# A change to a kernel

A Trainium2 kernel in raw Bass. Each change is traced through the code before it is run; then its result is given, and at the end why.

## The inputs

From the reference program:

~~~python
D_MODEL = 1024
BATCH = 1
SEQ = 1024
DEPTH = 2
DEC_BATCH = 8
DEC_SEQ = 4
PAST_LEN = 256
PAGE_SIZE = 128
N_MIXERS = 2
N_CONV_LAYERS = (DEPTH + 1) // 2
N_ATTN_LAYERS = DEPTH // 2
N_HEADS = 16
HEAD_DIM = D_MODEL // N_HEADS
CONV_WIDTH = 3
D_FF = 2816
Q_BLOCK = 128
NORM_EPS = 1e-6
SB_BIAS_MEAN = -6.0
kernel_name = "hybrid_shortconv_stickbreaking_convffn_step"
_drawn_inputs = setup_inputs
def setup_inputs(seed: int = 0) -> dict:
    key = jax.random.key(seed)
    ks = jax.random.split(key, 24)
    n_pages = PAST_LEN // PAGE_SIZE
    n_used = DEC_BATCH * n_pages
    n_pool = (5 * n_used + 3) // 4
    nrm = jax.random.normal
    f32 = jnp.float32
    d, w = D_MODEL, CONV_WIDTH
    perm = jax.random.permutation(ks[0], n_pool)[:n_used]
    page_table = perm.reshape(DEC_BATCH, n_pages).astype(jnp.int32)
    return {
        "x_prompt": nrm(ks[1], (BATCH, SEQ, d), f32),
        "x_sample": nrm(ks[2], (DEC_BATCH, DEC_SEQ, d), f32),
        "cache_k": nrm(ks[3], (N_ATTN_LAYERS, n_pool, PAGE_SIZE, N_HEADS, HEAD_DIM), f32),
        "cache_v": nrm(ks[4], (N_ATTN_LAYERS, n_pool, PAGE_SIZE, N_HEADS, HEAD_DIM), f32),
        "state_conv": nrm(ks[5], (N_CONV_LAYERS, DEC_BATCH, w - 1, d), f32),
        "state_ffn": nrm(ks[6], (DEPTH, DEC_BATCH, w - 1, D_FF), f32),
        "page_table": page_table,
        "norm_mix": 1.0 + 0.02 * nrm(ks[7], (DEPTH, d), f32),
        "norm_ffn": 1.0 + 0.02 * nrm(ks[8], (DEPTH, d), f32),
        "norm_final": 1.0 + 0.02 * nrm(ks[9], (d,), f32),
        "w_sc_in": nrm(ks[10], (N_CONV_LAYERS, d, 3 * d), f32) * d ** -0.5,
        "w_sc_dw": nrm(ks[11], (N_CONV_LAYERS, w, d), f32) * w ** -0.5,
        "w_sc_out": nrm(ks[12], (N_CONV_LAYERS, d, d), f32) * d ** -0.5,
        "w_qkv": nrm(ks[13], (N_ATTN_LAYERS, d, 3 * d), f32) * d ** -0.5,
        "w_o": nrm(ks[14], (N_ATTN_LAYERS, d, d), f32) * d ** -0.5,
        "sb_bias": SB_BIAS_MEAN + 0.5 * nrm(ks[19], (N_ATTN_LAYERS, N_HEADS), f32),
        "w_ffn_up": nrm(ks[15], (DEPTH, d, 2 * D_FF), f32) * d ** -0.5,
        "w_ffn_dw": nrm(ks[16], (DEPTH, w, D_FF), f32) * w ** -0.5,
        "b_ffn_dw": 0.01 * nrm(ks[17], (DEPTH, D_FF), f32),
        "w_ffn_down": nrm(ks[18], (DEPTH, D_FF, d), f32) * D_FF ** -0.5,
    }
def setup_inputs(seed=0):
    import zlib
    import numpy as np
    out = dict(_drawn_inputs(seed))
    spreads = {}
    factors = {'norm_final': 8.123,
     'sb_bias': 29.728,
     'b_ffn_dw': 8.0,
     'cache_k': 8.0,
     'cache_v': 8.0,
     'w_o': 8.0}
    for name, (base, spread) in spreads.items():
        noise = np.random.default_rng([zlib.crc32(name.encode()), seed]).standard_normal(out[name].shape)
        drawn = base * np.exp(spread * noise) if base else spread * noise
        out[name] = __import__('jax').numpy.asarray(drawn.astype(out[name].dtype))
    for name, factor in factors.items():
        out[name] = (out[name] * factor).astype(out[name].dtype)
    return out
~~~

## The kernel

This version passes the check below. Parts that the changes do not touch are left out, as marked.

~~~python
import concourse.bass as bass
from concourse import mybir
from contextlib import ExitStack
P = 128
D = 1024
KC = D // P
SEQ = 1024
NB, NT = 8, 4
NS = NB * NT
T = SEQ + NS
TJ = 3
TW = T // TJ
# ... lines 13 to 15 left out
H, DH = 16, 64
PAGES, PG = 2, 128
PAST = PAGES * PG
EPS = 1e-6
MASKED = -1e30
N_SC_IN, N_SC_OUT, N_FFN, N_QKV, N_WO = 3 * KC, KC, 3 * FC, 3 * KC, KC
# ... lines 22 to 24 left out
T_QKV = T_FFN0 + N_FFN
# ... lines 26 to 28 left out
RAW, SPLIT = 2, 3
# ... lines 30 to 34 left out
FULL = {}
FREE = {}
def _count():
    full, free = [0, 0], [0, 0]
    def phase(name, full0, full1, free0=None, free1=None):
        FULL[name] = tuple(full)
        FREE[name] = tuple(free)
        full[0] += full0
        full[1] += full1
        free[0] += full0 if free0 is None else free0
        free[1] += full1 if free1 is None else free1
    phase("norm0", 1, 0)
    phase("sc_in", N_SC_IN // 2, N_SC_IN // 2)
    phase("sc_out", KC // 2, KC // 2)
# ... lines 49 to 55 stand in the diff
    phase("norm4", 1, 0)
_count()
# ... lines 58 to 77 stand in the diff
    f32, f32r, bf16, i32 = mybir.dt.float32, mybir.dt.float32r, mybir.dt.bfloat16, mybir.dt.int32
    ACT, ALU = mybir.ActivationFunctionType, mybir.AluOpType
    ds = bass.ds
    ctx = ExitStack()
    with ctx:
        base = -(-nc.sbuf_base // 64) * 64
        arena = nc.sbuf_usable_end - base
        arena -= arena % 64
        ctx.enter_context(nc.sbuf_tensor("arena", [P, arena // 4], f32))
        top = [base]
        def at(offset, name, shape, dt):
            return nc.alloc_sbuf_tensor_at(name, shape, dt, offset=offset)
        def size(shape, dt):
            n = 1
            for d in shape[1:]:
                n *= d
            return -(-n * (2 if dt == bf16 else 4) // 32) * 32
        def sb(name, shape, dt=f32):
            t = at(top[0], name, shape, dt)
            top[0] += size(shape, dt)
            assert top[0] <= base + arena, name
            return t
        x = sb("x", [P, KC, T])
        h_at = top[0]
        h_hi = sb("h_hi", [P, KC, T], f32r)
        h_lo = sb("h_lo", [P, KC, T], f32r)
# ... lines 104 to 108 left out
        ident = sb("ident", [P, P])
        ident_b = sb("ident_b", [P, P], bf16)
        diag_b = sb("diag_b", [P, P], bf16)
# ... lines 112 to 117 left out
        new_sc = sb("new_sc", [P, KC, (1 + NB) * (CW - 1)])
        bias_h = sb("bias_h", [P, 2, H])
        bias_r = sb("bias_r", [P, 2])
        eps = sb("eps", [P, 1])
        bias_now = [sb(f"bias_now{n}", [P, 1]) for n in range(2)]
        bias_pair = sb("bias_pair", [P, 2, 2])
        page_row = sb("page_row", [1, NB * PAGES], i32)
        rstd = sb("rstd", [P, T])
        overlay = top[0]
        mixed = sb("mixed", [P, KC, T])
        after_mixed = top[0]
        ext = [sb(f"ext{n}", [P, T + CW - 1]) for n in range(2)]
        smp = [sb(f"smp{n}", [P, NB, CW - 1 + NT]) for n in range(2)]
        y = [sb(f"y{n}", [P, T]) for n in range(2)]
        square = [sb(f"square{n}", [P, T]) for n in range(2)]
        total = sb("total", [P, T])
        c_gate = [sb(f"c_gate{n}", [P, T]) for n in range(2)]
        new_ffn = sb("new_ffn", [P, FC, (1 + NB) * (CW - 1)])
        rstd2 = total
        top[0] = overlay
# ... lines 138 to 163 stand in the diff
        keep_s = [sb(f"keep_s{n}", [P, PAST + NS]) for n in range(2)]
# ... lines 165 to 178 stand in the diff
        w_high = sem("w_high")
        w_split = sem("w_split")
        w_used = sem("w_used")
        full = [sem("full0"), sem("full1")]
        taken = [sem("taken0"), sem("taken1")]
# ... lines 184 to 188 left out
        s_o_rows = sem("s_o_rows")
        s_o_turned = sem("s_o_turned")
        y_gained = sem("y_gained")
        y_by_pool = sem("y_by_pool")
        root_made = sem("root_made")
# ... lines 194 to 206 stand in the diff
        h_ready = sem("h_ready")
        smp_full = sem("smp_full")
        tapped = sem("tapped")
        convolved = sem("convolved")
# ... lines 211 to 217 stand in the diff
        beta_done = sem("beta_done")
        keep_done = sem("keep_done")
# ... lines 220 to 227 stand in the diff
        page_ids = sem("page_ids")
        s_set = sem("s_set")
# ... lines 230 to 242 left out
        block = ctx.enter_context(nc.Block())
        @block.sync
        def _(sp):
# ... lines 246 to 258 left out
            sp.dma_start(tap_ffn[:, :, :], taps_ffn).then_inc(consts, 16)
            sp.dma_start(ident[:, :], ident_in).then_inc(consts, 16)
            sp.dma_start(ident_b[:, :], ident_b_in).then_inc(consts, 16)
            sp.dma_start(diag_b[:, :], mask_diag).then_inc(consts, 16)
            for n in range(2, UNROLL):
                load_tile(n, n % RAW)
            sp.dma_start(new_b[:, :, :], mask_new).then_inc(consts, 16)
            sp.dma_start(bias_h[:, 0, :], bias_heads).then_inc(consts, 16)
            sp.dma_start(bias_r[:, 0:1], bias_rows).then_inc(consts, 16)
            sp.dma_start(st_ffn[:, :, :, :], state_ffn).then_inc(state_loaded, 16)
            early = T_WO + SPLIT + 1
            assert early % UNROLL == 0
            with sp.Fori(1, early // UNROLL) as i:
# ... lines 272 to 278 stand in the diff
                        return sp.value_load(page_row[0:1, ds(i * 8 + n * PAGES + g, 1)],
                                             min_val=0, max_val=cache_k.shape[0] - 1)
                    ids = [page(n, g) for n in (2 * pair, 2 * pair + 1) for g in range(PAGES)]
                    sp.wait_ge(s_scored, i * 2 + (pair + 1))
                    for n in (2 * pair, 2 * pair + 1):
                        for g in range(PAGES):
                            sp.dma_start(page_k[n][:, :, g, :],
                                         cache_k[ds(ids[n % 2 * PAGES + g], 1), :, :, :].rearrange("o p c t -> p (o c) t")).then_inc(page_k_in[n], 16)
                    sp.wait_ge(s_full, i * 2 + (pair + 1))
                    for n in (2 * pair, 2 * pair + 1):
                        for g in range(PAGES):
                            sp.dma_start(page_v[n][:, g, :],
                                         cache_v[ds(ids[n % 2 * PAGES + g], 1), :, :].rearrange("o p n -> p (o n)")).then_inc(page_v_in[n], 16)
# ... lines 292 to 298 left out
        def _(pool):
# ... lines 300 to 313 left out
            for j in range(TJ):
                block = slice(j * TW, (j + 1) * TW)
# ... lines 316 to 322 left out
        def _(pe):
            def three(o, w, c0, hi, lo, first, last, counts=False):
                mm = nc.tensor.matmul(o, w_hi[w][:, c0:c0 + P], hi, start=first, stop=False)
                if counts:
                    mm.then_inc(w_used, 1)
                nc.tensor.matmul(o, w_hi[w][:, c0:c0 + P], lo, start=False, stop=False)
                return nc.tensor.matmul(o, w_lo[w][:, c0:c0 + P], hi, start=False, stop=last)
            def norm_sum(name, nth):
                pe.wait_ge(summed, KC * (nth + 1))
                pe.wait_ge(taken[0], FREE[name][0] + 1)
                for j in range(TJ):
                    mm = nc.tensor.matmul(out[0][:, j, 0:TW], mean[:, :], total[:, j * TW:(j + 1) * TW],
                                          start=True, stop=True)
                mm.then_inc(full[0], 1)
            def linear(tile, ring, s, fill, h_base=None, midway=None):
                pe.wait_ge(w_split, tile + (RAW + 1))
                pe.wait_ge(taken[s], fill + 1)
                for k in range(KC):
                    if h_base is not None:
                        pe.wait_ge(h_ready, h_base + k + 1)
                    for j in range(TJ):
                        mm = three(out[s][:, j, 0:TW], ring, k * P, h_hi[:, k, j * TW:(j + 1) * TW],
                                   h_lo[:, k, j * TW:(j + 1) * TW], k == 0, k == KC - 1,
                                   k == j == 0)
                    if k == 2 and midway is not None:
                        midway()
                mm.then_inc(full[s], 1)
# ... lines 350 to 361 left out
            def down(tile, ring0, k0, name, trip, slot, group, early_release):
# ... lines 363 to 366 left out
                for f, kk in order:
# ... lines 368 to 373 left out
                    for j in range(TJ):
                        mm = three(out[s][:, j, 0:TW], (ring0 + kk) % SPLIT, f * P,
# ... lines 376 to 394 left out
            def sc_in(trip, first):
                for n in range(6):
                    s = (n + 1) % 2
                    linear(trip * 6 + n, n % SPLIT, s, trip * 3 + (FREE["sc_in"][s] + n // 2),
                           H_SC_IN if first and n == 0 else None)
                    if first and n == 0:
                        norm_sum("norm0", 0)
            sc_in(0, True)
            with pe.Fori(1, KC // 2) as i:
# ... lines 404 to 477 stand in the diff
            def sample_scores(bp):
                pe.wait_ge(s_set, bp + 1)
                bank_s = out[1][:, bp % 2, :]
                for b in range(2):
                    slot, rows = 2 * (bp % 2) + b, slice(64 * b, 64 * b + 64)
# ... lines 483 to 499 left out
            def sample_values(bp):
# ... lines 501 to 506 left out
                for b in range(2):
                    slot, rows = 2 * (bp % 2) + b, slice(64 * b, 64 * b + 64)
                    pe.wait_ge(page_v_in[slot], (bp // 2 + 1) * 32)
                    for half in range(2):
                        for g in range(PAGES):
                            mm = nc.tensor.matmul(out[0][rows, half, :], w_ts[:, g, rows],
# ... lines 513 to 515 left out
            def sample_out(bp):
                pe.wait_ge(s_o_rows, bp + 1)
                pe.wait_ge(s_out, bp + 1)
                for c in range(KC):
                    mm = nc.tensor.transpose(score[1][:, c * P:(c + 1) * P], o_rows[:, c * P:(c + 1) * P], ident[:, :])
# ... lines 521 to 536 left out
        def _(act):
            def act_op(o, i, func=ACT.Copy, **kw):
                return nc.scalar.activation(o, i, func, **kw)
# ... lines 540 to 647 left out
            with act.Fori(0, KC // 2) as i:
                for n in range(2):
# ... lines 650 to 656 left out
                    act.wait_ge(taken[s], i * 3 + (FREE["sc_in"][s] + (k + 1) // 2 + 2))
# ... lines 658 to 661 left out
            act.wait_ge(full[0], FULL["sc_out"][0])
            act.wait_ge(taken[1], FREE["sc_out"][1] + 1)
            split_mixed(lambda: act.wait_ge(taken[0], FREE["sc_out"][0] + 1))
            norm(1, "sc_out", 0, False)
            act.preload_act_table(ACT.Silu)
            ffn(0)
            norm(2, "ffn0", FFN_OUT - KC, False)
# ... lines 669 to 721 stand in the diff
                act_op(beta_s[bp % 2][:, :], z, ACT.Sigmoid, bias=bias_r[:, 0:1]).then_inc(s_beta, 1)
# ... lines 723 to 729 stand in the diff
                    sample_sigmoids(bp + 1)
                sample_rows(bp)
# ... lines 732 to 737 left out
            for j in range(TJ):
                act.wait_ge(y_made, Y_BY_DVE * (j + 1))
                act.wait_ge(y_by_pool, (KC - Y_BY_DVE) * (j + 1))
# ... lines 741 to 747 stand in the diff
            for s in range(2):
# ... lines 749 to 755 stand in the diff
            V.memset(mean[:, :], 1.0 / D).then_inc(made, 1)
            V.memset(eps[:, :], EPS).then_inc(made, 1)
            for n in range(2):
                V.memset(ext[n][:, 0:CW - 1], 0.0).then_inc(made, 1)
            def wide(t):
                return t.rearrange("p (a b) -> p a b", a=TJ)
            def norm(nth, add, h_first):
                def low(f):
                    dve.wait_ge(h_high, H_BASE[nth] + f + 1)
                    V.scalar_tensor_tensor(h_lo[:, f, :], x[:, f, :], gain[:, nth, f:f + 1],
                                           h_hi[:, f, :].bitcast(f32), ALU.mult, ALU.subtract).then_inc(h_ready, 1)
# ... lines 767 to 806 left out
            def conv(m, par, tap):
# ... lines 808 to 812 left out
                for n in range(1, CW):
# ... lines 814 to 820 left out
                    last = V.scalar_tensor_tensor(r, q[:, :, n:n + NT], tap(n), r, ALU.mult, ALU.add)
# ... lines 822 to 870 left out
            with dve.Fori(0, KC // 2) as i:
                for n in range(2):
# ... lines 873 to 884 left out
                    dve.wait_ge(taken[s], i * 3 + (FREE["sc_in"][s] + k // 2 + 2))
# ... lines 886 to 889 left out
                    V.tensor_tensor(y[n][:, :], y[n][:, :], rstd[:, :], ALU.mult).then_inc(y_scaled, 1)
                    dve.wait_ge(y_scaled, m + 1)
                    dve.wait_ge(full[s], i * 3 + (FULL["sc_in"][s] + k // 2 + 1))
                    V.tensor_tensor(mixed[:, ds(m, 1), :].rearrange("p o (a b) -> p (o a) b", a=TJ),
                                    y[n][:, :].rearrange("p (a b) -> p a b", a=TJ), result(s),
                                    ALU.mult).then_inc(taken[s], 1)
            split_mixed(H_SC_OUT)
# ... lines 897 to 945 stand in the diff
            def sample_q(bp):
                if bp >= 2:
                    dve.wait_ge(s_scored, bp + 1)
                for h in range(2):
                    rows = slice(DH * h, DH * h + DH)
# ... lines 951 to 955 left out
            def sample_weigh(bp):
# ... lines 957 to 960 left out
                n, w, back = PAST + NS, beta_s[bp % 2], keep_s[bp % 2][:, PAST + NS - 1:0:-1]
# ... lines 962 to 968 left out
            def sample_take(bp):
                dve.wait_ge(s_o_turned, bp + 1)
                for h in range(2):
                    rows = slice(DH * h, DH * h + DH)
# ... lines 973 to 990 left out
            sample_take(NB // 2 - 1)
            for n in range(2):
# ... lines 993 to 998 stand in the diff
            for j in range(TJ):
                block = slice(j * TW, (j + 1) * TW)
                dve.wait_ge(root_made, j + 1)
                V.reciprocal(rstd[:, block], total[:, block]).then_inc(rstd_made, 1)
                dve.wait_ge(rstd_made, 4 + j + 1)
                for f in range(Y_BY_DVE):
                    if j == 0:
                        dve.wait_ge(y_gained, f + 1)
                    V.tensor_tensor(y_rows[:, f, block], y_rows[:, f, block], rstd[:, block], ALU.mult).then_inc(y_made, 1)
def kernel(**inputs):
# ... lines 1009 to 1013 left out
    def by_features(v):
        v = v.reshape(v.shape[:-1] + (v.shape[-1] // P, P))
        return np.moveaxis(np.moveaxis(v, -1, 0), -1, 1)
    def tiles(w, order):
        k, n = w.shape
        t = w.reshape(k // P, P, n // P, P).transpose(2, 1, 0, 3).reshape(n // P, P, k)
        return t[order]
# ... lines 1021 to 1027 stand in the diff
        down = a["w_ffn_down"][layer].reshape(FC, P, D)
        rows = [up[0:4]]
        for g in range(1, PAIRS):
            rows += [up[4 * g:4 * g + 4], down[2 * g - 2:2 * g]]
        return rows + [down[FC - 2:]]
# ... lines 1033 to 1045 left out
    arrays = {
# ... lines 1047 to 1054 left out
        "bias_rows": np.tile(np.repeat(a["sb_bias"].reshape(H), NT), 2).reshape(P, 1),
# ... lines 1056 to 1076 left out
    k_p, k_s = by_tokens(got["k_out"])
    v_p, v_s = by_tokens(got["v_out"])
# ... lines 1079 to 1088 left out
~~~

## The check

Each version is built for the chip and then run in the instruction-level simulator with its race detector on. The run must end, and the outputs must be finite and agree with the reference within bounds. A version can fail by a data race, a semaphore race, a deadlock, NaN or inf, wrong values, a read of memory that it has not written, or a refusal by the build. The simulator fills memory that was never written with NaN and refuses most reads of bytes that still belong to an earlier tile.

## Change 1, to the kernel above

~~~diff
--- before.py
+++ after.py
@@ -49,7 +49,7 @@
     phase("norm1", 1, 0)
     phase("ffn0", FFN_OUT // 2, FFN_OUT // 2)
     phase("norm2", 1, 0)
-    phase("qkv", 2 * KC, KC, 3 * KC, 2 * KC)
+    phase("qkv", 0, 0)
     phase("wo", KC // 2, KC // 2)
     phase("norm3", 1, 0)
     phase("ffn1", FFN_OUT // 2, FFN_OUT // 2)
@@ -58,20 +58,34 @@
 M_SC, M_FFN = 0, (KC, KC + FC)
 H_SC_IN, H_SC_OUT, H_FFN0, H_QKV, H_WO, H_FFN1 = (KC * n for n in range(6))
 QT = SEQ // P
-TILE_ORDER = [QT - 1 - n for n in range(QT)]
-STEPS = [(i, h) for i in TILE_ORDER for h in range(2)]
-UNITS = [(j, first, min(4, i + 1 - first)) for j, (i, h) in enumerate(STEPS) for first in range(0, i + 1, 4)]
-BY_ACT = [STEPS[j][0] >= 4 and first == 0 for j, first, n in UNITS]
-N_STEPS, N_UNITS = len(STEPS), len(UNITS)
-W_T = 4
-AHEAD = W_T - 1
+STEPS = QT
+TILE = [QT - 1 - s for s in range(STEPS)]
+WIDTH = [P * (i + 1) for i in TILE]
+WIDE = [i >= 4 for i in TILE]
+N_WIDE = sum(WIDE)
+CHUNKS = 3 * TJ
+PER_HEAD = 2 * STEPS
+PER_TURN = 2 * (STEPS + N_WIDE)
+PER_SECOND = 2 * N_WIDE
+PER_VALUES = STEPS + N_WIDE
+TURN_0, VALUES_0, FIRST_0, OUT_0 = 4, 5, 1, 1
+def blocks(s, u):
+    return range(4 * u, min(4 * u + 4, TILE[s] + 1))
+def turns(s, u, h):
+    if s < 0:
+        return turns(s + STEPS, u, h) - PER_TURN
+    return 2 * (s + sum(WIDE[:s])) + 2 * u + h + 1
+def values_done(s, u):
+    if s < 0:
+        return values_done(s + STEPS, u) - PER_VALUES
+    return s + 1 + sum(WIDE[:s + u])
+def second_done(s):
+    return 2 * sum(WIDE[:s + 1])
+def pair_count(pair, more=None):
+    if more is None:
+        return lambda per, n: pair * per + n
+    return lambda per, n: pair * (2 * per) + (more * per + n)
 Y_BY_DVE = 5
-def copied(u):
-    return BY_ACT[u], sum(a == BY_ACT[u] for a in BY_ACT[:u + 1])
-def first_unit(j):
-    return min(u for u in range(N_UNITS) if UNITS[u][0] == j)
-def turned_by(j):
-    return 1 + max(u for u in range(N_UNITS) if UNITS[u][0] == j)
 def build(nc, x_in, weights, taps_sc, taps_ffn, state_sc, state_ffn, gains, bias_heads, bias_rows,
           cache_k, cache_v, pages, mask_diag, mask_new, ident_in, ident_b_in,
           y_out, k_out, v_out, conv_out, ffn_out):
@@ -138,26 +152,27 @@
         a_hi = sb("a_hi", [P, 2, 2, T], f32r)
         a_lo = sb("a_lo", [P, 2, 2, T], f32r)
         assert top[0] == after_mixed
-        q_t = sb("q_t", [P, T])
-        k_t = sb("k_t", [P, T])
-        v_t = sb("v_t", [P, T])
-        v_rows = sb("v_rows", [P, QT, P])
         q_s = sb("q_s", [P, KC, NS])
         k_s = sb("k_s", [P, KC, NS])
         v_s = sb("v_s", [P, KC, NS])
         after_s = top[0]
-        beta = [sb(f"beta{n}", [P, SEQ]) for n in range(2)]
-        keep = [sb(f"keep{n}", [P, SEQ]) for n in range(2)]
+        q_t = [sb(f"q_t{n}", [P, T]) for n in range(2)]
+        k_t = [sb(f"k_t{n}", [P, T]) for n in range(2)]
+        v_t = sb("v_t", [P, T])
+        v_rows = sb("v_rows", [P, QT, P])
+        w_second = [sb(f"w_second{h}", [P, 4, P]) for h in range(2)]
+        top[0] = base
+        beta = [[sb(f"beta{n}{h}", [P, SEQ]) for h in range(2)] for n in range(2)]
+        keep = [sb(f"keep{h}", [P, SEQ]) for h in range(2)]
         prod = sb("prod", [P, SEQ])
-        w_t = [sb(f"w_t{n}", [P, 4, P]) for n in range(W_T)]
+        w_first = [sb(f"w_first{h}", [P, 4, P]) for h in range(2)]
+        assert top[0] <= h_at
         top[0] = h_at
         page_k = [sb(f"page_k{n}", [P, KC, PAGES, PG]) for n in range(4)]
         page_v = [sb(f"page_v{n}", [P, PAGES, D]) for n in range(4)]
         assert top[0] <= h_end
-        top[0] = after_mixed
+        top[0] = after_s
         q_rows = [sb(f"q_rows{n}", [P, KC * (P + 2 * NT)]) for n in range(2)]
-        assert top[0] <= after_s - 3 * size(q_s.shape, f32)
-        top[0] = after_s
         v_new = sb("v_new", [NS, D])
         o_rows = sb("o_rows", [P, D])
         beta_s = [sb(f"beta_s{n}", [P, PAST + NS]) for n in range(2)]
@@ -165,14 +180,18 @@
         prod_s = sb("prod_s", [P, PAST + NS])
         w_ts = sb("w_ts", [P, PAGES + 1, P])
         y_rows = at(h_at, "y_rows", [P, KC, T], f32)
+        x_spill = nc.dram_tensor("x_spill", (KC, P, T), f32, kind="Internal").ap()
         bank = [ctx.enter_context(nc.psum_tensor(f"bank{n}", [P, 3 if n < 2 else 2, 512], f32)) for n in range(3)]
         out = [bank[0], bank[1]]
         spare = bank[2]
         def result(s):
             return out[s][:, :, 0:TW]
         score = [out[1][:, 0:2, :].rearrange("p a b -> p (a b)"), spare[:, :, :].rearrange("p a b -> p (a b)")]
-        turned = [out[1][:, 2, :], out[0][:, 2, :]]
-        attended = out[0][:, 0:2, :].rearrange("p a b -> p (a b)")
+        def projected(n):
+            return out[0][:, n, 0:TW]
+        turned = [out[0][:, 2, :], out[1][:, 2, :]]
+        attended = out[0][:, 1, :]
+        o_s = out[0][:, 0:2, :].rearrange("p a b -> p (a b)")
         def sem(name):
             return ctx.enter_context(nc.semaphore(name))
         raw_loaded = [sem(f"raw_loaded{n}") for n in range(RAW)]
@@ -194,13 +213,21 @@
         consts = sem("consts")
         state_loaded = sem("state_loaded")
         made = sem("made")
-        kv_free = sem("kv_free")
+        x_spilled = sem("x_spilled")
+        x_back = sem("x_back")
+        lin_full = sem("lin_full")
+        lin_taken = sem("lin_taken")
+        q_copied = sem("q_copied")
+        k_copied = sem("k_copied")
+        v_copied = sem("v_copied")
+        k_stored = sem("k_stored")
+        v_stored = sem("v_stored")
+        att_out = sem("att_out")
         negated = sem("negated")
         rstd_made = sem("rstd_made")
         bias_set = sem("bias_set")
         pair_bias_set = sem("pair_bias_set")
         split_begun = sem("split_begun")
-        new_copied = sem("new_copied")
         squared = sem("squared")
         summed = sem("summed")
         h_high = sem("h_high")
@@ -211,7 +238,6 @@
         silued = sem("silued")
         a_high = sem("a_high")
         a_ready = sem("a_ready")
-        kv_stored = sem("kv_stored")
         v_turned = sem("v_turned")
         v_ready = sem("v_ready")
         scored = sem("scored")
@@ -220,8 +246,8 @@
         scanned = sem("scanned")
         weighed = sem("weighed")
         turn_done = sem("turn_done")
-        w_t_by_act = sem("w_t_by_act")
-        w_t_by_dve = sem("w_t_by_dve")
+        first_copied = sem("first_copied")
+        second_copied = sem("second_copied")
         pv_done = sem("pv_done")
         page_k_in = [sem(f"page_k_in{n}") for n in range(4)]
         page_v_in = [sem(f"page_v_in{n}") for n in range(4)]
@@ -272,7 +298,7 @@
                 for u in range(UNROLL):
                     load_tile(i * UNROLL + u, u % RAW)
             sp.wait_ge(page_ids, 16)
-            sp.wait_ge(taken[0], FREE["qkv"][0] + 3 * (KC - 1) + 2 + 1)
+            sp.wait_ge(lin_taken, CHUNKS * KC)
             with sp.Fori(0, 2) as i:
                 for pair in range(2):
                     def page(n, g):
@@ -404,74 +430,114 @@
                 sc_in(i, False)
             tiles_of("sc_out", T_SC_OUT, H_SC_OUT)
             ffn(0)
-            def scores(pair, j):
-                i, h = STEPS[j]
-                rows = slice(DH * h, DH * h + DH)
-                pe.wait_ge(keep_done, pair * N_STEPS + (j + 1))
-                width = P * (i + 1)
+            def scores(count, s, par):
+                i, width = TILE[s], WIDTH[s]
+                pe.wait_ge(keep_done, count(PER_HEAD, 2 * s + 2))
                 for n0 in range(0, width, 512):
                     n1 = min(n0 + 512, width)
-                    nc.tensor.matmul(score[j % 2][:, n0:n1], q_t[rows, i * P:(i + 1) * P], k_t[rows, n0:n1],
-                                     start=True, stop=n1 < width)
-                nc.tensor.matmul(score[j % 2][:, width - P:width], ident_b[:, :], diag_b[:, :],
-                                 start=False, stop=True).then_inc(scored, 1)
-            def unit_copied(pair, u):
-                by_act, n = copied(u)
-                if by_act:
-                    pe.wait_ge(w_t_by_act, pair * sum(BY_ACT) + n)
+                    for h in range(2):
+                        rows = slice(DH * h, DH * h + DH)
+                        nc.tensor.matmul(score[h][:, n0:n1], q_t[par][rows, i * P:(i + 1) * P],
+                                         k_t[par][rows, n0:n1], start=True, stop=n1 < width)
+                for h in range(2):
+                    nc.tensor.matmul(score[h][:, width - P:width], ident_b[:, :], diag_b[:, :],
+                                     start=False, stop=True).then_inc(scored, 1)
+            def project(count, n, bank_n, half=None, h_base=None):
+                w, j = n // TJ, n % TJ
+                ring = (T_QKV + w) % SPLIT
+                for k in range(KC) if half is None else range(half * KC // 2, (half + 1) * KC // 2):
+                    if k == 0 and j == 0:
+                        pe.wait_ge(w_split, count(3, T_QKV + w + (RAW + 1)))
+                    if h_base is not None:
+                        pe.wait_ge(h_ready, h_base + k + 1)
+                    mm = three(projected(bank_n), ring, k * P, h_hi[:, k, j * TW:(j + 1) * TW],
+                               h_lo[:, k, j * TW:(j + 1) * TW], k == 0, k == KC - 1, j == k == 0)
+                    if k == KC - 1:
+                        mm.then_inc(lin_full, 1)
+            def turn(count, s, u):
+                for h in range(2):
+                    if u == 0:
+                        pe.wait_ge(weighed, count(PER_HEAD, 2 * s + h + 2))
+                    if u == 1:
+                        pe.wait_ge(first_copied, count(PER_HEAD, 2 * s + h + 1 + FIRST_0))
+                    elif s == 0:
+                        pe.wait_ge(v_ready, count(2, 2))
+                    elif WIDE[s - 1]:
+                        pe.wait_ge(second_copied, count(PER_SECOND, second_done(s - 1) - 1 + h))
+                    else:
+                        pe.wait_ge(first_copied, count(PER_HEAD, 2 * (s - 1) + h + 1 + FIRST_0))
+                    for b in blocks(s, u):
+                        mm = nc.tensor.transpose(turned[h][:, (b - 4 * u) * P:(b - 4 * u + 1) * P],
+                                                 beta[s % 2][h][:, b * P:(b + 1) * P], ident[:, :])
+                    mm.then_inc(turn_done, 1)
+            def turn_v(count):
+                pe.wait_ge(lin_taken, count(CHUNKS, CHUNKS))
+                pe.wait_ge(first_copied, count(PER_HEAD, FIRST_0))
+                for b in range(QT):
+                    mm = nc.tensor.transpose(turned[b // 4][:, b % 4 * P:(b % 4 + 1) * P],
+                                             v_t[:, b * P:(b + 1) * P], ident[:, :])
+                mm.then_inc(v_turned, 1)
+            def values(count, s, u):
+                i = TILE[s]
+                if u == 0:
+                    pe.wait_ge(first_copied, count(PER_HEAD, 2 * s + 2 + FIRST_0))
+                    if s == 0:
+                        pe.wait_ge(att_out, count(2, OUT_0))
+                    elif s == 4:
+                        pe.wait_ge(att_out, count(2, 1 + OUT_0))
                 else:
-                    pe.wait_ge(w_t_by_dve, pair * (N_UNITS - sum(BY_ACT)) + n)
-            def turn(pair, u):
-                j, first, n = UNITS[u]
-                pe.wait_ge(weighed, pair * N_STEPS + (j + 2))
-                if u >= 2:
-                    unit_copied(pair, u - 2)
-                for b in range(n):
-                    mm = nc.tensor.transpose(turned[u % 2][:, b * P:(b + 1) * P],
-                                             beta[j % 2][:, (first + b) * P:(first + b + 1) * P], ident[:, :])
-                mm.then_inc(turn_done, 1)
-            def values(pair, u):
-                j, first, n = UNITS[u]
-                i, h = STEPS[j]
-                unit_copied(pair, u)
-                for b in range(n):
-                    mm = nc.tensor.matmul(attended[DH * h:DH * h + DH, i * P:(i + 1) * P],
-                                          v_rows[:, first + b, DH * h:DH * h + DH], w_t[u % W_T][:, b, :],
-                                          start=first + b == 0, stop=first + b == i)
+                    pe.wait_ge(second_copied, count(PER_SECOND, second_done(s)))
+                w = (w_first, w_second)[u]
+                for b in blocks(s, u):
+                    for h in range(2):
+                        cols = slice(DH * h, DH * h + DH)
+                        mm = nc.tensor.matmul(attended[cols, i % 4 * P:(i % 4 + 1) * P], v_rows[:, b, cols],
+                                              w[h][:, b - 4 * u, :], start=b == 0, stop=b == i)
                 mm.then_inc(pv_done, 1)
+            def attend(count, after, par):
+                for s in range(STEPS):
+                    if s + 1 < STEPS:
+                        scores(count, s + 1, par)
+                    elif after is not None:
+                        pe.wait_ge(lin_taken, after(CHUNKS, 2 * TJ))
+                        scores(after, 0, 1 - par)
+                    if s == 0:
+                        turn_v(count)
+                    elif WIDE[s - 1]:
+                        values(count, s - 1, 1)
+                    if after is not None:
+                        pe.wait_ge(lin_taken, after(CHUNKS, s))
+                        project(after, s, 0, 0)
+                        if s == STEPS - 1:
+                            project(after, s, 0, 1)
+                    turn(count, s, 0)
+                    if after is not None:
+                        if s == STEPS - 1:
+                            pe.wait_ge(lin_taken, after(CHUNKS, STEPS))
+                            project(after, STEPS, 0)
+                        else:
+                            project(after, s, 0, 1)
+                    values(count, s, 0)
+                    if WIDE[s]:
+                        turn(count, s, 1)
             norm_sum("norm2", 2)
-            with pe.Fori(0, KC) as c:
-                tile = c * 3 + T_QKV
-                f0 = c * 3 + FREE["qkv"][0]
-                f1 = c * 2 + FREE["qkv"][1]
-                def first_scores():
-                    pe.wait_ge(taken[0], f0 + 2)
-                    pe.wait_ge(taken[1], f1 + 2)
-                    scores(c, 0)
-                    scores(c, 1)
-                pe.wait_ge(taken[1], f1 + 1)
-                linear(tile, T_QKV % SPLIT, 0, f0, H_QKV)
-                linear(tile + 1, (T_QKV + 1) % SPLIT, 1, f1)
-                linear(tile + 2, (T_QKV + 2) % SPLIT, 0, f0 + 1, None, first_scores)
-                for u in range(-AHEAD, N_UNITS):
-                    ahead = u + AHEAD
-                    if ahead < N_UNITS:
-                        j, first, _ = UNITS[ahead]
-                        if first == 0 and j + 2 < N_STEPS:
-                            scores(c, j + 2)
-                        turn(c, ahead)
-                    if u == -AHEAD:
-                        pe.wait_ge(taken[0], f0 + 3)
-                        for b in range(QT):
-                            mm = nc.tensor.transpose(attended[:, b * P:(b + 1) * P],
-                                                     v_t[:, b * P:(b + 1) * P], ident[:, :])
-                        mm.then_inc(v_turned, 1)
-                    if u == 0:
-                        pe.wait_ge(v_ready, c + 1)
-                    if u >= 0:
-                        values(c, u)
+            first = pair_count(0)
             pe.wait_ge(taken[0], FREE["wo"][0] + 1)
             pe.wait_ge(taken[1], FREE["wo"][1] + 1)
+            for n in range(CHUNKS):
+                if n >= 2:
+                    pe.wait_ge(lin_taken, n - 1)
+                project(first, n, n % 2, None, H_QKV if n == 0 else None)
+                if n == 2 * TJ:
+                    scores(first, 0, 0)
+            with pe.Fori(0, (KC - 2) // 2) as i:
+                for q in range(2):
+                    attend(pair_count(i, q), pair_count(i, q + 1), q)
+            attend(pair_count(KC - 2), pair_count(KC - 1), 0)
+            attend(pair_count(KC - 1), None, 1)
+            pe.wait_ge(att_out, 2 * KC + OUT_0)
+            pe.wait_ge(keep_done, PER_HEAD * KC + 2)
+            pe.wait_ge(v_copied, KC)
             for c in range(KC):
                 mm = nc.tensor.transpose(score[1][0:NS, c * P:(c + 1) * P], v_s[:, c, :], ident[:, :])
             mm.then_inc(s_vturned, 1)
@@ -669,53 +735,79 @@
             act.wait_ge(negated, 2)
             act.wait_ge(stored, 32)
             act.preload_act_table(ACT.Sigmoid)
-            with act.Fori(0, KC) as c:
-                def new_tokens(dst, src):
-                    act_op(dst[:, ds(c, 1), :].rearrange("p o t -> p (o t)"), src[:, SEQ:T]).then_inc(new_copied, 1)
-                def sigmoids(j):
-                    i, h = STEPS[j]
-                    width = P * (i + 1)
-                    act.wait_ge(scored, c * N_STEPS + (j + 1))
-                    if j >= 2:
-                        act.wait_ge(turn_done, c * N_UNITS + turned_by(j - 2))
-                    act_op(beta[j % 2][:, 0:width], score[j % 2][:, 0:width], ACT.Sigmoid,
+            def new_tokens(count, dst, src, copied):
+                act_op(dst[:, ds(count(1, 0), 1), :].rearrange("p o t -> p (o t)"), src[:, SEQ:T]).then_inc(copied, 1)
+            def bias_of(count):
+                act_op(bias_pair[:, :, :], bias_h[:, :, ds(count(2, 0), 2)]).then_inc(pair_bias_set, 1)
+                act.wait_ge(pair_bias_set, count(1, 1))
+            def store_k(count, par):
+                act.wait_ge(lin_taken, count(CHUNKS, TJ))
+                act.dma_start(k_out[ds(count(1, 0), 1), :, :].rearrange("o p t -> p (o t)"),
+                              k_t[par][:, :]).then_inc(k_stored, 16)
+                new_tokens(count, k_s, k_t[par], k_copied)
+            def keep_q(count, par):
+                act.wait_ge(lin_taken, count(CHUNKS, 2 * TJ))
+                new_tokens(count, q_s, q_t[par], q_copied)
+            def store_v(count):
+                act.wait_ge(lin_taken, count(CHUNKS, CHUNKS))
+                act.dma_start(v_out[ds(count(1, 0), 1), :, :].rearrange("o p t -> p (o t)"),
+                              v_t[:, :]).then_inc(v_stored, 16)
+                new_tokens(count, v_s, v_t, v_copied)
+            def sigmoids(count, s):
+                for h in range(2):
+                    width = WIDTH[s]
+                    act.wait_ge(scored, count(PER_HEAD, 2 * s + h + 1))
+                    before = s - 2
+                    act.wait_ge(turn_done, count(PER_TURN, turns(before, int(WIDE[before]), h) + TURN_0))
+                    act_op(beta[s % 2][h][:, 0:width], score[h][:, 0:width], ACT.Sigmoid,
                            bias=bias_pair[:, 0, h:h + 1]).then_inc(beta_done, 1)
-                    act.wait_ge(scanned, c * N_STEPS + (j + 1))
-                    act_op(keep[j % 2][:, 0:width], score[j % 2][:, 0:width], ACT.Sigmoid, scale=-1.0,
+                    act.wait_ge(scanned, count(PER_HEAD, 2 * s + h + 1))
+                    act_op(keep[h][:, 0:width], score[h][:, 0:width], ACT.Sigmoid, scale=-1.0,
                            bias=bias_pair[:, 1, h:h + 1]).then_inc(keep_done, 1)
-                def copy_turned(u):
-                    act.wait_ge(turn_done, c * N_UNITS + (u + 1))
-                    if u >= W_T:
-                        act.wait_ge(pv_done, c * N_UNITS + (u - W_T + 1))
-                    n = UNITS[u][2]
-                    act_op(w_t[u % W_T][:, 0:n, :].rearrange("p a b -> p (a b)"),
-                           turned[u % 2][:, 0:n * P]).then_inc(w_t_by_act, 1)
-                act.wait_ge(taken[0], c * 3 + (FREE["qkv"][0] + 2))
-                act_op(bias_pair[:, :, :], bias_h[:, :, ds(c * 2, 2)]).then_inc(pair_bias_set, 1)
-                new_tokens(q_s, q_t)
-                act.wait_ge(taken[1], c * 2 + (FREE["qkv"][1] + 2))
-                act.dma_start(k_out[ds(c, 1), :, :].rearrange("o p t -> p (o t)"), k_t[:, :]).then_inc(kv_stored, 16)
-                new_tokens(k_s, k_t)
-                act.wait_ge(new_copied, c * 3 + 2)
-                act.wait_ge(pair_bias_set, c + 1)
-                sigmoids(0)
-                sigmoids(1)
-                act.wait_ge(taken[0], c * 3 + (FREE["qkv"][0] + 3))
-                act.dma_start(v_out[ds(c, 1), :, :].rearrange("o p t -> p (o t)"), v_t[:, :]).then_inc(kv_stored, 16)
-                new_tokens(v_s, v_t)
-                act.wait_ge(v_turned, c + 1)
-                act_op(v_rows[:, :, :].rearrange("p a b -> p (a b)"), attended).then_inc(v_ready, 1)
-                for j in range(N_STEPS):
-                    if BY_ACT[first_unit(j)]:
-                        copy_turned(first_unit(j))
-                    if j + 2 < N_STEPS:
-                        sigmoids(j + 2)
-                act.wait_ge(pv_done, c * N_UNITS + N_UNITS)
-                act_op(mixed[:, ds(c, 1), SEQ // 2:SEQ].rearrange("p o t -> p (o t)"),
-                       attended[:, SEQ // 2:SEQ]).then_inc(taken[1], 1)
-                act.wait_ge(kv_stored, c * 32 + 32)
-                act.wait_ge(new_copied, c * 3 + 3)
-                act.sem_inc(kv_free, 1)
+            def copy_first(count, s):
+                n = len(blocks(s, 0))
+                act.wait_ge(pv_done, count(PER_VALUES, values_done(s - 1, 0) + VALUES_0))
+                for h in range(2):
+                    act.wait_ge(turn_done, count(PER_TURN, turns(s, 0, h) + TURN_0))
+                    act_op(w_first[h][:, 0:n, :].rearrange("p a b -> p (a b)"),
+                           turned[h][:, 0:n * P]).then_inc(first_copied, 1)
+            def take_attended(count, s, u, half):
+                act.wait_ge(pv_done, count(PER_VALUES, values_done(s, u) + VALUES_0))
+                act_op(mixed[:, ds(count(1, 0), 1), 512 * half:512 * half + 512].rearrange("p o t -> p (o t)"),
+                       attended).then_inc(att_out, 1)
+            def attend(count, after, par):
+                for s in range(STEPS):
+                    if s == 0:
+                        store_v(count)
+                    if s + 1 < STEPS:
+                        sigmoids(count, s + 1)
+                    elif after is not None:
+                        bias_of(after)
+                        sigmoids(after, 0)
+                    if s == 4:
+                        take_attended(count, 3, 1, 1)
+                    copy_first(count, s)
+                    if s == 4 and after is not None:
+                        store_k(after, 1 - par)
+                    if s == STEPS - 1:
+                        if after is not None:
+                            keep_q(after, 1 - par)
+                        take_attended(count, s, 0, 0)
+            for f in range(KC):
+                act.dma_start(x_spill[f, :, :], x[:, f, :]).then_inc(x_spilled, 16)
+            first = pair_count(0)
+            store_k(first, 0)
+            keep_q(first, 0)
+            bias_of(first)
+            act.wait_ge(x_spilled, 16 * KC)
+            sigmoids(first, 0)
+            with act.Fori(0, (KC - 2) // 2) as i:
+                for q in range(2):
+                    attend(pair_count(i, q), pair_count(i, q + 1), q)
+            attend(pair_count(KC - 2), pair_count(KC - 1), 0)
+            attend(pair_count(KC - 1), None, 1)
+            for f in range(KC):
+                act.dma_start(x[:, f, :], x_spill[f, :, :]).then_inc(x_back, 16)
             def sample_sigmoids(bp):
                 act.wait_ge(s_scored, bp + 3)
                 z = out[1][:, bp % 2, 0:PAST + NS]
@@ -723,7 +815,7 @@
                 act_op(keep_s[bp % 2][:, :], z, ACT.Sigmoid, scale=-1.0, bias=bias_r[:, 1:2]).then_inc(s_keep, 1)
             def sample_rows(bp):
                 act.wait_ge(s_full, bp + 3)
-                act_op(o_rows[:, :], attended).then_inc(s_o_rows, 1)
+                act_op(o_rows[:, :], o_s).then_inc(s_o_rows, 1)
             sample_sigmoids(0)
             for bp in range(NB // 2):
                 if bp + 1 < NB // 2:
@@ -741,7 +833,8 @@
                 act.dma_start(y_out[:, :, j * TW:(j + 1) * TW].rearrange("f p t -> p f t"),
                               y_rows[:, :, j * TW:(j + 1) * TW]).then_inc(stored, 16)
             act.wait_ge(stored, 16 * (3 + TJ))
-            act.wait_ge(kv_stored, 32 * KC)
+            act.wait_ge(k_stored, 16 * KC + 16)
+            act.wait_ge(v_stored, 16 * KC)
         @block.vector
         def _(dve):
             V = nc.vector
@@ -749,7 +842,13 @@
                 dve.sem_inc(taken[s], 1)
             dve.sem_inc(scanned, 2)
             dve.sem_inc(keep_done, 2)
-            dve.sem_inc(kv_free, 1)
+            dve.sem_inc(k_stored, 16)
+            dve.sem_inc(k_copied, 1)
+            dve.sem_inc(q_copied, 1)
+            dve.sem_inc(turn_done, TURN_0)
+            dve.sem_inc(pv_done, VALUES_0)
+            dve.sem_inc(first_copied, FIRST_0)
+            dve.sem_inc(att_out, OUT_0)
             dve.sem_inc(s_out, 1)
             dve.sem_inc(a_ready, 2)
             dve.sem_inc(weighed, 1)
@@ -897,49 +996,78 @@
             norm(1, lambda f: add_x(f, "sc_out", f, 0), False)
             last_add = ffn(0)
             norm(2, last_add, False)
-            with dve.Fori(0, KC) as c:
-                def take(dst, s, full_nth, scale=None):
-                    dve.wait_ge(full[s], full_nth + 1)
-                    if scale is None:
-                        V.tensor_tensor(wide(dst[:, :]), result(s), wide(rstd[:, :]), ALU.mult).then_inc(taken[s], 1)
-                    else:
-                        V.scalar_tensor_tensor(wide(dst[:, :]), result(s), scale, wide(rstd[:, :]),
-                                               ALU.mult, ALU.mult).then_inc(taken[s], 1)
-                def copy_turned(u):
-                    dve.wait_ge(turn_done, c * N_UNITS + (u + 1))
-                    if u >= W_T:
-                        dve.wait_ge(pv_done, c * N_UNITS + (u - W_T + 1))
-                    n = UNITS[u][2]
-                    V.tensor_copy(w_t[u % W_T][:, 0:n, :].rearrange("p a b -> p (a b)"),
-                                  turned[u % 2][:, 0:n * P]).then_inc(w_t_by_dve, 1)
-                def weigh(j):
-                    i = STEPS[j][0]
-                    width = P * (i + 1)
-                    dve.wait_ge(beta_done, c * N_STEPS + (j + 1))
-                    dve.wait_ge(keep_done, c * N_STEPS + (j + 3))
-                    dve.wait_ge(weighed, c * N_STEPS + (j + 1))
-                    back = keep[j % 2][:, width - 1:0:-1]
-                    V.tensor_tensor_scan(prod[:, width - 1:0:-1], back, back, 1.0,
-                                         ALU.mult, ALU.bypass).then_inc(scanned, 1)
-                    dve.wait_ge(scanned, c * N_STEPS + (j + 3))
-                    V.tensor_tensor(beta[j % 2][:, 0:width - 1], beta[j % 2][:, 0:width - 1], prod[:, 1:width],
-                                    ALU.mult).then_inc(weighed, 1)
-                dve.wait_ge(kv_free, c + 1)
-                take(q_t, 0, c * 2 + FULL["qkv"][0], DH ** -0.5)
-                take(k_t, 1, c + FULL["qkv"][1])
-                weigh(0)
-                weigh(1)
-                take(v_t, 0, c * 2 + (FULL["qkv"][0] + 1))
-                for u in range(N_UNITS):
-                    if not BY_ACT[u]:
-                        copy_turned(u)
-                    j, first, _ = UNITS[u]
-                    if u + 1 < N_UNITS and UNITS[u + 1][0] == j + 1 and j + 2 < N_STEPS:
-                        weigh(j + 2)
-                dve.wait_ge(pv_done, c * N_UNITS + N_UNITS)
-                V.tensor_copy(mixed[:, ds(c, 1), 0:SEQ // 2].rearrange("p o t -> p (o t)"),
-                              attended[:, 0:SEQ // 2]).then_inc(taken[0], 1)
-            dve.wait_ge(kv_free, KC + 1)
+            def take(count, n, par, reuse):
+                j = n % TJ
+                block = slice(j * TW, (j + 1) * TW)
+                if reuse is not None and n == 0:
+                    dve.wait_ge(k_stored, reuse(16, 16))
+                    dve.wait_ge(k_copied, reuse(1, 1))
+                if reuse is not None and n == TJ:
+                    dve.wait_ge(q_copied, reuse(1, 1))
+                if reuse is not None and n == 2 * TJ:
+                    dve.wait_ge(v_stored, reuse(16, 16))
+                    dve.wait_ge(v_copied, reuse(1, 1))
+                bank_n = 0 if reuse is not None else n % 2
+                dve.wait_ge(lin_full, count(CHUNKS, n + 1))
+                if n // TJ == 1:
+                    V.scalar_tensor_tensor(q_t[par][:, block], projected(bank_n), DH ** -0.5, rstd[:, block],
+                                           ALU.mult, ALU.mult).then_inc(lin_taken, 1)
+                else:
+                    dst = k_t[par] if n < TJ else v_t
+                    V.tensor_tensor(dst[:, block], projected(bank_n), rstd[:, block], ALU.mult).then_inc(lin_taken, 1)
+            def copy_second(count, s):
+                n = len(blocks(s, 1))
+                dve.wait_ge(pv_done, count(PER_VALUES, values_done(s - 1 if s else 3 - STEPS, 1) + VALUES_0))
+                for h in range(2):
+                    dve.wait_ge(turn_done, count(PER_TURN, turns(s, 1, h) + TURN_0))
+                    V.tensor_copy(w_second[h][:, 0:n, :].rearrange("p a b -> p (a b)"),
+                                  turned[h][:, 0:n * P]).then_inc(second_copied, 1)
+            def copy_v(count):
+                dve.wait_ge(v_turned, count(1, 1))
+                for n in range(2):
+                    V.tensor_copy(v_rows[:, 4 * n:4 * n + 4, :].rearrange("p a b -> p (a b)"),
+                                  turned[n]).then_inc(v_ready, 1)
+            def weigh(count, s, h):
+                n, width, w = 2 * s + h, WIDTH[s], beta[s % 2][h]
+                dve.wait_ge(beta_done, count(PER_HEAD, n + 1))
+                dve.wait_ge(keep_done, count(PER_HEAD, n + 3))
+                dve.wait_ge(weighed, count(PER_HEAD, n + 1))
+                back = keep[h][:, width - 1:0:-1]
+                V.tensor_tensor_scan(prod[:, width - 1:0:-1], back, back, 1.0,
+                                     ALU.mult, ALU.bypass).then_inc(scanned, 1)
+                dve.wait_ge(scanned, count(PER_HEAD, n + 3))
+                V.tensor_tensor(w[:, 0:width - 1], w[:, 0:width - 1], prod[:, 1:width],
+                                ALU.mult).then_inc(weighed, 1)
+            def attend(count, after, par):
+                for s in range(STEPS):
+                    if s and after is not None:
+                        take(after, s - 1, 1 - par, count)
+                    if s and WIDE[s - 1]:
+                        copy_second(count, s - 1)
+                    weigh(count, s, 1)
+                    if s == 0:
+                        copy_v(count)
+                    if s + 1 < STEPS:
+                        weigh(count, s + 1, 0)
+                    elif after is not None:
+                        take(after, s, 1 - par, count)
+                        weigh(after, 0, 0)
+                        take(after, s + 1, 1 - par, count)
+            first = pair_count(0)
+            for n in range(CHUNKS):
+                take(first, n, 0, None)
+            weigh(first, 0, 0)
+            with dve.Fori(0, (KC - 2) // 2) as i:
+                for q in range(2):
+                    attend(pair_count(i, q), pair_count(i, q + 1), q)
+            attend(pair_count(KC - 2), pair_count(KC - 1), 0)
+            attend(pair_count(KC - 1), None, 1)
+            dve.wait_ge(pv_done, PER_VALUES * KC + VALUES_0)
+            dve.wait_ge(q_copied, KC + 1)
+            dve.wait_ge(k_copied, KC + 1)
+            dve.wait_ge(v_copied, KC)
+            dve.wait_ge(k_stored, 16 * KC + 16)
+            dve.wait_ge(v_stored, 16 * KC)
             for n in range(2):
                 V.memset(q_rows[n][:, :], 0.0).then_inc(made, 1)
             dve.wait_ge(made, 6)
@@ -993,6 +1121,7 @@
                 V.memset(ext[n][:, 0:CW - 1], 0.0).then_inc(made, 1)
             dve.wait_ge(made, 8)
             split_mixed(H_WO)
+            dve.wait_ge(x_back, 16 * KC)
             norm(3, lambda f: add_x(f, "wo", f, 0), False)
             last_add = ffn(1)
             norm(4, last_add, False)
@@ -1021,7 +1150,7 @@
     tokens = np.concatenate([a["x_prompt"].reshape(SEQ, D), a["x_sample"].reshape(NS, D)])
     chunks = np.arange(KC)
     sc_in = tiles(a["w_sc_in"][0], np.stack([KC + chunks, 2 * KC + chunks, chunks], 1).ravel())
-    qkv = tiles(a["w_qkv"][0], np.stack([chunks, KC + chunks, 2 * KC + chunks], 1).ravel())
+    qkv = tiles(a["w_qkv"][0], np.stack([KC + chunks, chunks, 2 * KC + chunks], 1).ravel())
     def ffn(layer):
         hidden = np.arange(FC)
         up = tiles(a["w_ffn_up"][layer], np.stack([hidden, FC + hidden], 1).ravel())
~~~

### Trace

1. The diff, in order.
 - `phase("qkv", 0, 0)`: the qkv phase no longer counts on `full`/`taken`.
 - Constants: 8 steps of two heads, `PER_TURN` 24, `PER_VALUES` 12, `CHUNKS` 9, start offsets 4, 5, 1, 1.
 - SBUF: `beta`, `keep`, `prod`, `w_first` move to `base` (over `x`). `q_t`, `k_t` are doubled, and `q_rows` moves to `after_s`.
 - DRAM `x_spill`. PSUM: `projected(n)` is out[0] bank 0 or 1, `attended` is out[0] bank 1, `turned` is bank 2 of out[0] and out[1], and `score` is unchanged.
 - Semaphores: `lin_full`, `lin_taken`, separate copy and store counts, `x_spilled`, `x_back`, `first_copied`, `second_copied`, `att_out`.
 - SP: the page loads wait for `lin_taken` 72.
 - PE, ACT, DVE: attention is rewritten so that the next pair's projection runs inside the current pair.
 - Tails: new final waits, the `x_back` wait, and the tile order K, Q, V.

2. Space. x takes 8·1056·4 = 33792 bytes. The new tenants take beta 16384, keep 8192, prod 4096 and w_first 4096, in all 32768, so `assert top[0] <= h_at` holds. From `after_s`, q_t, k_t, v_t, v_rows and w_second take 29312 bytes, which is less than the set they replace.

3. Is x saved before beta covers it? ACT issues eight stores and runs `act.wait_ge(x_spilled, 16 * KC)` before `sigmoids(first, 0)`. DVE's reads of x for `h_lo` reach ACT through `h_ready`, the projection and `scored`. On return, ACT's `x_back` loads follow the last `take_attended`, whose `pv_done` wait covers the last turns, scans and values. DVE waits 128 before `norm(3, ...)`. This closes.

4. Counts. `turns(0,0,h)` = 1+h, `turns(0,1,h)` = 3+h, and `turns(7,0,h)` = 23+h, so a pair makes 24.
 - `sigmoids` at s=0 takes `turns(6,0,h) - 24 + 4` = 1+h, already met by the initial 4. For pair c it is 24c+1+h, exactly the count after step 6 of pair c-1. At s=2 it waits for 7+h, the second turn of step 0.
 - `values_done`: (0,0)=1, (0,1)=2, (3,1)=8, (7,0)=12, which matches PE's order.
 - `scanned` 2s+h+1 and `keep_done` 2s+h+3 match their initial 2. `weighed` 2s+h+2 matches its initial 1.

5. Turned banks. `turn(0,0)` waits for `v_ready` 2 per pair. `turn(s,1)` waits for `first_copied` 2s+h+2, the copy of step s by that head. Step s+1 waits for `second_copied` 2s+1+h. `attended` is guarded at s=0 and s=4 by `att_out`. No bank is shared with `score`, so the steady state is guarded.

6. Weights. `project` flags the first matmul of each tile with `j == k == 0`, one `w_used` per tile as in `linear`. The ring is `(T_QKV + w) % SPLIT`, with three tiles per pair and SPLIT 3. The K, Q, V order of `np.stack([KC + chunks, chunks, 2 * KC + chunks], 1)` agrees with `n // TJ == 1` being q.

7. The opening loop of PE, by hand. `if n >= 2: pe.wait_ge(lin_taken, n - 1)`; bank n%2 is free once take n-2 is done, which is a count of n-1. That is right for the bank.
 - DVE's takes: n = 0, 1, 2 write k columns 0-351, 352-703, 704-1055; n = 3, 4, 5 do the same for q. Take n brings `lin_taken` to n+1.
 - At n=6, PE waits for `lin_taken` 5, so takes 0 to 4 are done. It issues `project(first, 6, 0)` and then, by `if n == 2 * TJ: scores(first, 0, 0)`, the scores.

8. Does `scores(first, 0, 0)` have its q? `TILE[0]` is 7, so it reads `q_t[0][rows, 896:1024]`. Those columns lie in 704-1055, written by take n=5, which brings `lin_taken` to 6. The only wait passed before is 5.
 - Inside `scores` stands `pe.wait_ge(keep_done, count(PER_HEAD, 2))`, a wait for 2, met by DVE's initial `sem_inc(keep_done, 2)`.
 - Inside `project` for n=6, k=0, j=0 there is a `w_split` wait for the V tile. Its producer is in lines left out; nothing printed ties it to take 5.
 - `lin_full` 6 lets DVE begin take 5, but PE does not wait for its end.
 - The first PE wait for 6 stands at n=7, after the scores.
 The write of `q_t[0]` columns 704-1055 by DVE and the read by PE are therefore unordered. The steady-state code differs: `pe.wait_ge(lin_taken, after(CHUNKS, 2 * TJ))` asks for 6 before `scores(after, 0, ...)`.

9. Could time hide it? Project 6 has 24 matmuls of 352 columns, so in practice take 5 probably lands first and the values may be right. But the engines are independent processors which only semaphores order, as the Trainium skill says on its architecture page. Elapsed time supplies no order.

10. Are k's columns safe? Takes 0 to 2 need a count of 3, and 5 is waited for. For later pairs q is safe by the line in step 8.

11. Stores. `take(after, 0, ...)` waits for `k_stored` 16c+16, meant as the store of pair c-1 being done (initial 16). The store of pair c is issued at s=4 of pair c-1, before DVE reaches that wait, and nothing orders its issue after the end of the store of c-1. Both add single steps to `k_stored`. The Trainium skill's DMA page warns that with two DMAs in flight on one semaphore the count can fill from the later one. First meeting: pair 1 at s=1, a wait for 32, with store 1 possibly open. This may be a second fault, a whole pair later. `v_stored` has no such overlap, because v_t's next write waits for the current store.

12. Tail. `q_rows` covers q_t and the start of k_t[0]. DVE waits for `pv_done`, all three copied counts and both stores before the memset. PE waits for `att_out` 17, `keep_done` and `v_copied` before reusing score[1] and out[0]. SP's `lin_taken` 72 comes after the last read of h. Hidden sample lines are not guessed at.

13. Weighing. The missing count on q's last chunk is met in the opening, before the first score, on every schedule; the shared `k_stored` comes a pair later. The forecast is a data race between DVE's take of chunk 5 and PE's first scores on `q_t[0]`.

Verdict before the run: it fails with a data race (chance of passing: 6 in 100).

### Result

The version failed with a data race.

~~~text
RaceCondition: Single-core race (core 0)
READ(q_t0_97) without proper synchronization with prior op WRITE(q_t0_97) which is DVE instruction #466, but this READ is only synchronized with DVE instructions through #465.
Prior Instruction I-10312 : DVE TensorScalarPtr wait:S[lin_full]>=6 out=[dt.float32@q_t0_97_set+704:[[1056, 128], [1, 352]]] in=[dt.float32@bank0_set+512:[[1536, 128], [1, 352]], 0.125, dt.float32@rstd_78_set+704:[[1056, 128], [1, 352]]] op0=AluOpType.mult reverse0=False op1=AluOpType.mult reverse1=False apply_transpose=False is_tensor_scalar_addr=False is_scalar_tensor_tensor=True is_tensor_tensor_scan=False negate_second_output=False  update:S[lin_taken]++1
Current Instruction I-3763 :  PE Matmult wait:S[keep_done]>=2 out=[dt.float32@bank1_set:[[1536, 128], [1, 512]]] in=[dt.float32@k_t0_99_set:[[1056, 64], [1, 512]], dt.float32@q_t0_97_set+896:[[1056, 64], [1, 128]]] start_tensor_calc=True stop_tensor_calc=True tile_size=(64, 128) tile_position=(0, 0) 
~~~

## Trying a fix

Step 8 found it: the message's WRITE is take n=5 (q_t0+704, `lin_taken`), its READ the first score matmul (q_t0+896), waiting only on `keep_done`. The repair supplies `lin_taken` 6 there. Step 11's shared `k_stored` gets its missing order before each later store.

~~~diff
--- before.py
+++ after.py
@@ -530,4 +530,5 @@
                 project(first, n, n % 2, None, H_QKV if n == 0 else None)
                 if n == 2 * TJ:
+                    pe.wait_ge(lin_taken, 2 * TJ)
                     scores(first, 0, 0)
             with pe.Fori(0, (KC - 2) // 2) as i:
@@ -743,4 +744,5 @@
             def store_k(count, par):
                 act.wait_ge(lin_taken, count(CHUNKS, TJ))
+                act.wait_ge(k_stored, count(16, 16))
                 act.dma_start(k_out[ds(count(1, 0), 1), :, :].rearrange("o p t -> p (o t)"),
                               k_t[par][:, :]).then_inc(k_stored, 16)
~~~

Take 5 needs only `project` 5, already issued, so the wait for 6 cannot deadlock and orders the q write before the scores. ACT's wait for 16c+16 counts the initial 16 and stores 0 to c-1, all issued earlier; store c then follows every increment that DVE's equal wait counts. Both add no space and change no count. The remaining risk is a fault in lines left out or in the sample tail, which the first race hid. Chance of passing: 83 in 100.

The patched version failed with a data race.

~~~text
RaceCondition: Single-core race (core 0)
WRITE(bias_pair_76) without proper synchronization with prior op READ(bias_pair_76) which is Activation instruction #320, but this WRITE is only synchronized with Activation instructions through #319.
Prior Instruction I-8676 : ACT Activation wait:S[turn_done]>=R[Activation_tmp_8664] out=[dt.float32@beta10_107_set:[[1024, 128], [1, 128]]] in=[dt.float32@bank1_set:[[1536, 128], [1, 128]], dt.float32@bias_pair_76_set:[[4, 128], [1, 1]], 1, 0] func=ActivationFunctionType.Sigmoid  update:S[beta_done]++1
Current Instruction I-8705 : ACT Activation out=[dt.float32@bias_pair_76_set:[[4, 128], [1, 4]]] in=[dt.float32@bias_h_71_set:R[Activation_tmp_8703][[32, 128], [16, 2], [1, 2]], 0, 1, 0] func=ActivationFunctionType.Copy  update:S[pair_bias_set]++1
~~~

### A second try, on top of the first

The race on `q_t[0]` is gone; another that it hid now shows. WRITE is `bias_of`'s copy into `bias_pair`. READ is Activation #320, the `beta[1][0]` sigmoid of width 128, which is s=7, h=0, using `bias_pair[:, 0, 0:1]`. In `attend`, `bias_of(after)` follows `sigmoids(count, 7)` directly. ACT has waited on nothing that covers #320, only through #319. Trace step 11 and the rest treat other buffers; the old loop reached its bias copy only after a `taken[0]` wait. The rewrite moved the copy right behind the last sigmoids. The repair waits for their completion. For pair p the last keep sigmoid brings `keep_done` to 2 + 16(p+1), which is `after(PER_HEAD, 2)`. A wait inside `bias_of` serves the loop and both unrolled pairs, while the first pair finds the initial 2.

~~~diff
--- before.py
+++ after.py
@@ -740,4 +740,5 @@
                 act_op(dst[:, ds(count(1, 0), 1), :].rearrange("p o t -> p (o t)"), src[:, SEQ:T]).then_inc(copied, 1)
             def bias_of(count):
+                act.wait_ge(keep_done, count(PER_HEAD, 2))
                 act_op(bias_pair[:, :, :], bias_h[:, :, ds(count(2, 0), 2)]).then_inc(pair_bias_set, 1)
                 act.wait_ge(pair_bias_set, count(1, 1))
~~~

The counted increments are the initial 2 and all 16 keep sigmoids of every finished pair; the last is the last reader of `bias_pair`, so the overwrite follows all four step-7 reads. Those sigmoids are already issued and need nothing later from ACT, so no deadlock arises. The next keep sigmoid comes after the wait and cannot race on the count. No space or count changes. A further same-engine hazard in the sample tail or left-out lines remains possible. Chance of passing: 80 in 100.

The patched version passed the check.

The run confirms that the patched version passes in the simulator; it was not run on a chip. The patch cures the faults. It gives up an overlap between successive K stores, and ACT's bias copy now waits for the last sigmoids. No message shown names `k_stored`, so none proves that hunk needed. The second try's "both unrolled pairs" is false: `attend(pair_count(KC - 1), None, 1)` never reaches `bias_of`. Its "directly" and "right behind" are false too: `copy_first(count, 6)` stands between `sigmoids(count, 7)` and `bias_of(after)`, but its waits reach only the turns of step 6 and the values before them, so they do not cover the step-7 reads.

## Why change 1 failed

For `q_t[0]` the rule is that engines run in parallel and only semaphores order them, as the Trainium skill's architecture page states. Before the change, `first_scores` waited for `taken[0]` f0 + 2 and `taken[1]` f1 + 2, which covered the whole q and k takes. On a chip the scores could read q before it is written; the 24 matmuls of project 6 would likely hide it, but that was not run.

The second fault has its own rule: program order on ACT does not satisfy the check for an overwrite by one activation of what an earlier activation reads. A wait that covers the read's completion, or an explicit drain, has to stand between them. Whether a chip would overwrite `bias_pair` too early was not run. Before the change, the `taken[0]` wait before the bias copy supplied it. DVE's q take, which raised that count, came after `weigh` had waited on `keep_done` for each step of the previous pair.

The trace in hindsight. The forecast was right. Steps 7 and 8 decided it: bank reuse needs 5, the scores need 6. The trace missed the overwrite of `bias_pair`, which stands in printed lines and which the first race hid.

Step 5 is too broad: "Step s+1 waits for `second_copied` 2s+1+h" holds only after a wide step, s = 0 to 3; after s = 4 to 6 the wait is `first_copied` 2s+h+2. Its conclusion about the turned banks survives. Step 2's last comparison holds only against the whole old set of 45440 bytes, with the old `q_t`, `k_t`, `v_t` and `v_rows` that lay before `after_s`; the old tenants from `after_s` alone took 28672, less than 29312. The space still fits, because `after_s` itself moved down.

Step 8 left the `w_split` producer open, in left-out lines; the first message settles that it gives no order. Step 9's timing is a guess.

Step 11's shared `k_stored` was not shown to be a fault. An increment that a wait does not count is safe when ordered after the wait or after the counted increments; store 1 is ordered after neither, which alone does not make it a fault. The patched version adds that order, but no message shown names `k_stored`.

To carry over. When projection chunks are pipelined through alternating banks, check separately that a wait sized for bank reuse also covers the newest chunk that the next consumer reads. When the rewrite of an operand moves, check that some wait, direct or through another engine, or an explicit drain still orders it after its last readers complete, also when they run on the same engine.
